# A change to a kernel

A Trainium2 kernel in Tile. Each change is traced through the code before it is run; then its result is given, and at the end why.

## The inputs

From the reference program:

~~~python
D_MODEL = 1024
BATCH = 1
SEQ = 1024
DEPTH = 1
HEAD_DIM = D_MODEL // 16
CONV_HEADS = 6
POOL_GROUPS = 4
SGU_HEADS = 6
CONV_W = CONV_HEADS * HEAD_DIM
POOL_W = POOL_GROUPS * HEAD_DIM
SGU_W = SGU_HEADS * HEAD_DIM
D_MIX = CONV_W + POOL_W + SGU_W
D_IN = 3 * CONV_W + POOL_W + 2 * SGU_W
CONV_K = 3
POOL_WINDOWS = (2, 4, 8, 16)
CHUNK = 128
N_EXPERTS = 32
N_GROUPS = 4
EXPERTS_PER_GROUP = N_EXPERTS // N_GROUPS
TOP_K = 2
D_FF = D_MODEL // 2
ROW_BLOCK = 128
ADA_CHUNKS = 6
DEEPNORM_ALPHA = (2 * DEPTH) ** 0.25
DEEPNORM_BETA = (8 * DEPTH) ** -0.25
LN_EPS = 1e-5
kernel_name = "hybrid_conv_pool_sgu_grouped_moe_deepnorm"
_drawn_inputs = setup_inputs
def setup_inputs(seed: int = 0) -> dict:
    key = jax.random.key(seed)
    ks = jax.random.split(key, 24)
    f32 = jnp.float32
    nrm = lambda k, shape, sc: jax.random.normal(k, shape, f32) * sc
    L, D = DEPTH, D_MODEL
    return {
        "x": nrm(ks[0], (BATCH, SEQ, D), 1.0),
        "c": nrm(ks[1], (BATCH, D), 1.0),
        "w_ada": nrm(ks[2], (L, D, ADA_CHUNKS * D), 0.5 * D ** -0.5),
        "b_ada": nrm(ks[3], (L, ADA_CHUNKS * D), 0.01),
        "w_in": nrm(ks[4], (L, D, D_IN), D ** -0.5),
        "conv_w": nrm(ks[5], (L, CONV_K, CONV_W), CONV_K ** -0.5),
        "conv_b": nrm(ks[6], (L, CONV_W), 0.01),
        "pool_w": nrm(ks[7], (L, POOL_GROUPS, HEAD_DIM, HEAD_DIM), HEAD_DIM ** -0.5),
        "pool_scale": 1.0 + nrm(ks[8], (L, POOL_W), 0.1),
        "sgu_ln_g": 1.0 + nrm(ks[9], (L, SGU_W), 0.01),
        "sgu_ln_b": nrm(ks[10], (L, SGU_W), 0.01),
        "sgu_w": nrm(ks[11], (L, SGU_HEADS, CHUNK, CHUNK), CHUNK ** -0.5),
        "sgu_b": 1.0 + nrm(ks[12], (L, SGU_HEADS, CHUNK), 0.01),
        "w_out": nrm(ks[13], (L, D_MIX, D), DEEPNORM_BETA * D_MIX ** -0.5),
        "ln1_g": 1.0 + nrm(ks[14], (L, D), 0.01),
        "ln1_b": nrm(ks[15], (L, D), 0.01),
        "w_router": nrm(ks[16], (D, N_EXPERTS), D ** -0.5),
        "b_router": nrm(ks[17], (N_EXPERTS,), 0.01),
        "w_gate": nrm(ks[18], (L, N_EXPERTS, D, D_FF), D ** -0.5),
        "w_up": nrm(ks[19], (L, N_EXPERTS, D, D_FF), D ** -0.5),
        "w_down": nrm(ks[20], (L, N_EXPERTS, D_FF, D), DEEPNORM_BETA * D_FF ** -0.5),
        "ln2_g": 1.0 + nrm(ks[21], (L, D), 0.01),
        "ln2_b": nrm(ks[22], (L, D), 0.01),
    }
def setup_inputs(seed=0):
    import zlib
    import numpy as np
    out = dict(_drawn_inputs(seed))
    spreads = {}
    factors = {'b_ada': 3.76,
     'conv_b': 23.793,
     'pool_scale': 6.601,
     'sgu_ln_g': 23.529,
     'sgu_ln_b': 37.513,
     'sgu_b': 25.058,
     'ln1_g': 4.267,
     'ln1_b': 4.443,
     'b_router': 5.821,
     'ln2_g': 170.983,
     'ln2_b': 172.814}
    for name, (base, spread) in spreads.items():
        noise = np.random.default_rng([zlib.crc32(name.encode()), seed]).standard_normal(out[name].shape)
        drawn = base * np.exp(spread * noise) if base else spread * noise
        out[name] = __import__('jax').numpy.asarray(drawn.astype(out[name].dtype))
    for name, factor in factors.items():
        out[name] = (out[name] * factor).astype(out[name].dtype)
    return out
~~~

## The kernel

This version passes the check below. Parts that the changes do not touch are left out, as marked.

~~~python
from contextlib import ExitStack
import concourse.bass as bass
import concourse.tile as tile
from concourse import mybir
from concourse._compat import with_exitstack
F32 = mybir.dt.float32
F32R = mybir.dt.float32r
BF = mybir.dt.bfloat16
I32 = mybir.dt.int32
U32 = mybir.dt.uint32
AF = mybir.ActivationFunctionType
OP = mybir.AluOpType
# ... lines 13 to 15 left out
P = 128
D = 1024
S = 1024
NT = S // P
KD = D // P
# ... lines 21 to 37 left out
def hybrid_trunk(ctx: ExitStack, tc: tile.TileContext, x, c, w_ada, b_ada, w_in, conv_w, conv_b,
# ... lines 39 to 46 left out
    const = ctx.enter_context(tc.tile_pool(name="const", bufs=1))
    rp = ctx.enter_context(tc.tile_pool(name="rp", bufs=NR))
    qp = ctx.enter_context(tc.tile_pool(name="qp", bufs=12))
# ... lines 50 to 56 left out
    def qt(shape, name, dt=F32):
        return qp.tile(shape, dt, tag="q", name=name)
# ... lines 59 to 85 left out
    before = const.tile([P, P], BF, name="before")
    nc.vector.tensor_scalar(before, jp, 0.0, None, op0=OP.is_gt)
    ones = const.tile([P, P], F32, name="ones")
    nc.vector.memset(ones, 1.0)
# ... lines 90 to 116 left out
        ps = tp("pt_ps")
# ... lines 118 to 140 left out
        ps = tp("ws_ps")
# ... lines 142 to 145 left out
    def gate_bias():
        ps = tp("gb_ps")
        for hd in range(6):
            h0 = HD * (hd % 2)
            nc.tensor.matmul(ps[h0:h0 + HD, hd // 2 * P:(hd // 2 + 1) * P], ones[:, 0:HD], wst[:, hd], start=True, stop=True)
# ... lines 151 to 161 left out
    QC = D // 4
# ... lines 163 to 181 left out
    def make_cond(g):
        acc = qt([P, 2, QC], "acc0")
        for k in range(KD):
            w = ada_w[2 * g + k // 4][:, :, k % 4]
            if k == 0:
                nc.vector.tensor_scalar(acc, w, cact[:, 0:1], None, op0=OP.mult)
            else:
                nc.vector.scalar_tensor_tensor(acc, w, cact[:, k:k + 1], acc, op0=OP.mult, op1=OP.add)
# ... lines 190 to 192 left out
        ps = tp("cs_ps")
        for h in range(2):
            for j in range(2):
                nc.tensor.transpose(ps[:, (2 * h + j) * P:(2 * h + j + 1) * P], acc[:, h, j * P:(j + 1) * P], ident)
# ... lines 197 to 205 left out
    nb = len(order)
# ... lines 207 to 211 left out
    def split_in(w):
        wh = qt([P, KD, P], "w_hi", F32R)
        nc.scalar.activation(wh, w, AF.Copy)
# ... lines 215 to 233 left out
    def make_h(half, k):
        ps = tp("xt_ps")
        for j in range(4):
            nc.tensor.transpose(ps[:, j * P:(j + 1) * P], xq[k // 2][:, half, j, k % 2 * P:(k % 2 + 1) * P], ident)
        hf = qt([P, 512], "hf")
        nc.scalar.activation(hf, ps, AF.Identity, scale=cond[:, 1, k:k + 1], bias=cond[:, 0, k:k + 1])
        o = (slice(None), k % 2, slice(half * 512, half * 512 + 512))
        nc.scalar.activation(hh[k // 2][o], hf, AF.Copy)
        nc.vector.tensor_sub(hl[k // 2][o], hf, hh[k // 2][o].bitcast(F32))
    def z_part(wh, wl, ps, k, h):
        rhh = hh[k // 2][:, k % 2, h * 512:(h + 1) * 512]
        rhl = hl[k // 2][:, k % 2, h * 512:(h + 1) * 512]
        nc.tensor.matmul(ps[:, h], wh, rhh, start=k == 0, stop=False)
        nc.tensor.matmul(ps[:, h], wh, rhl, start=False, stop=False)
        nc.tensor.matmul(ps[:, h], wl, rhh, start=False, stop=k == KD - 1)
    y = []
    def put_y(b, write):
        if not y:
            y.extend(rt([P, KD, 2 * P], f"y{i}") for i in range(4))
        for i in range(4):
            write(y[i][:, b], slice(2 * i * P, (2 * i + 2) * P))
    gc_sb, gb_sb, pool_in, mixed = {}, {}, {}, {}
    def conv(b, ps):
        pr = qt([P, S], "prod")
        nc.vector.tensor_mul(pr, ps, gc_sb[b])
        acc = qt([P, S], "conv")
        nc.scalar.activation(acc, pr, AF.Identity, scale=par[:, 22 + b:23 + b], bias=par[:, 25 + b:26 + b])
        for lag in (1, 2):
            q = 22 + b - 3 * lag
            nc.vector.scalar_tensor_tensor(acc[:, lag:], pr[:, :S - lag], par[:, q:q + 1], acc[:, lag:],
                                           op0=OP.mult, op1=OP.add)
        put_y(b, lambda o, sl: nc.vector.tensor_mul(o, acc[:, sl], gb_sb[b][:, sl]))
    def pool(b, ps):
        p0 = qt([P, S], "pool0")
        nc.scalar.activation(p0, ps, AF.Copy)
        means = qt([P, S], "poolm")
        cur, width = p0, 1
        while width < WINS[2 * b + 1]:
            nxt = qt([P, S], "poolw")
            nc.vector.tensor_add(nxt[:, width:], cur[:, width:], cur[:, :S - width])
            nc.scalar.activation(nxt[:, :width], cur[:, :width], AF.Copy)
            cur, width = nxt, 2 * width
            for g in (2 * b, 2 * b + 1):
                if WINS[g] == width:
                    sl = slice(HD * (g % 2), HD * (g % 2) + HD)
                    nc.vector.scalar_tensor_tensor(means[sl], cur[sl], 1.0 / width, p0[sl],
                                                   op0=OP.mult, op1=OP.subtract)
                    nc.vector.tensor_mul(means[sl, :width], cur[sl, :width], rcnt[sl, b, :width])
                    nc.vector.tensor_sub(means[sl, :width], means[sl, :width], p0[sl, :width])
        pool_in[b] = means
    def pool_mix(b):
        ps = zp("pm_ps")
        for h in range(2):
            nc.tensor.matmul(ps[:, h], pw[:, b], pool_in[b][:, h * 512:(h + 1) * 512], start=True, stop=True)
        put_y(3 + b, lambda o, sl: nc.scalar.activation(o, flat(ps)[:, sl], AF.Copy, scale=par[:, 28 + b:29 + b]))
    vt, vn = {}, []
    v_mv = const.tile([P, NT, 2], F32, name="v_mv")
    def v_turn(t):
        ps = tp("v_ps")[:, :SW]
        for b in range(3):
            nc.tensor.transpose(ps[:, b * P:(b + 1) * P], vt[b][:, t * P:(t + 1) * P], ident)
        if t % 4 == 0:
            vn.append(rt([P, 4, SW], f"vn{t // 4}"))
        st = small([P, 6], "v_st")
        nc.vector.bn_stats(st, ps)
        nc.vector.bn_aggr(v_mv[:, t], st)
        nc.scalar.activation(vn[t // 4][:, t % 4], ps, AF.Copy)
    def v_norm(g):
        r = v_mv[:, 4 * g:4 * g + 4, 1]
        nc.scalar.activation(r, r, AF.Sqrt, bias=eps)
        nc.vector.reciprocal(r, r)
        for j in range(4):
            o, mv = vn[g][:, j], v_mv[:, 4 * g + j]
            nc.vector.tensor_scalar(o, o, mv[:, 0:1], mv[:, 1:2], op0=OP.subtract, op1=OP.mult)
    def sgu_mix(j):
        ps = zp("mix_ps")
        for n in range(NT):
            for h in range(2):
                hd = 2 * j + h
                nc.tensor.matmul(ps[h * HD:(h + 1) * HD, n // 4, (n % 4) * P:(n % 4 + 1) * P],
                                 vn[n // 4][:, n % 4, hd * HD:(hd + 1) * HD], wst[:, hd], start=True, stop=True)
        mixed[j] = qt([P, S], "mix")
        nc.vector.scalar_tensor_tensor(
            mixed[j].rearrange("p (n t) -> p n t", t=P), flat(ps).rearrange("p (n t) -> p n t", t=P),
            par[:, 30 + j:31 + j], bs[:, j:j + 1, :].to_broadcast([P, NT, P]), op0=OP.mult, op1=OP.add)
    g2row = const.tile([P, D], F32, name="g2row")
    later = {}
    def ada_rows(acc, i):
        ps = zp("ada_ps")
        for h in range(2):
            nc.tensor.matmul(ps[:, h], ones, acc[:, i * D + h * 512:i * D + (h + 1) * 512], start=True, stop=True)
        return flat(ps)
    def rest_of_ada():
        w = {}
        def load(i):
            if i < 2 * KD:
                j, k = 1 + i // KD, i % KD
                w[i] = rt([P, 2 * D], "ada_w")
                nc.sync.dma_start(w[i], w_ada[k * P:(k + 1) * P, j * 2 * D:(j + 1) * 2 * D])
        def begin(j):
            later[j] = rt([P, 2 * D], "ada_acc")
            nc.gpsimd.memset(later[j], 0.0)
            nc.gpsimd.dma_start(later[j][0:1], b_ada[None, j * 2 * D:(j + 1) * 2 * D])
        begin(1)
        load(0)
        load(1)
        yield
        for i in range(2 * KD):
            if i == KD:
                yield "rows"
                begin(2)
            a = later[1 + i // KD]
            nc.vector.scalar_tensor_tensor(a, w.pop(i), cact[:, i % KD:i % KD + 1], a, op0=OP.mult, op1=OP.add)
            load(i + 2)
            yield
    def rows_first():
        later["g1"] = qt([P, D], "g1row")
        nc.scalar.activation(later["g1"], ada_rows(later[1], 0), AF.Copy)
        later["sh2"] = qt([P, D], "sh2")
        nc.scalar.activation(later["sh2"], ada_rows(later[1], 1), AF.Copy)
    def load_ln1():
        ln1 = later["ln1"] = rt([P, 2, D], "ln1")
        nc.gpsimd.dma_start(ln1[:, 0], bcast(ln1_g[0], D))
        nc.gpsimd.dma_start(ln1[:, 1], bcast(ln1_b[0], D))
    def rows_second():
        ln1 = later["ln1"]
        mod = later["mod"] = rt([P, 2, D], "mod")
        ps = ada_rows(later[2], 0)
        for h in range(2):
            nc.vector.scalar_tensor_tensor(mod[:, h], ps, 1.0, ln1[:, h], op0=OP.add, op1=OP.mult)
        nc.vector.tensor_add(mod[:, 1], mod[:, 1], later["sh2"])
        nc.scalar.activation(g2row, ada_rows(later[2], 1), AF.Copy)
        nc.scalar.activation(ln1, ln1, AF.Copy, scale=ALPHA)
    def finish(i, ps):
        kind, b, _ = order[i]
        if kind in ("gc", "gb", "v"):
            t = qt([P, S], kind)
            nc.scalar.activation(t, flat(ps), AF.Copy)
            {"gc": gc_sb, "gb": gb_sb, "v": vt}[kind][b] = t
        elif kind == "xc":
            conv(b, flat(ps))
        elif kind == "p":
            pool(b, flat(ps))
        else:
            put_y(5 + b, lambda o, sl: nc.vector.tensor_mul(o, flat(ps)[:, sl], mixed[b][:, sl]))
    ysp = {}
    def split_y(t, k0=0, k1=KD):
        if k0 == 0:
            ysp[t] = qt([P, KD, P], "y_hi", F32R), qt([P, KD, P], "y_lo", F32R)
        hi, lo = (v[:, k0:k1] for v in ysp[t])
        v = y[t // 2][:, k0:k1, t % 2 * P:(t % 2 + 1) * P]
        nc.scalar.activation(hi, v, AF.Copy)
        nc.vector.tensor_sub(lo, v, hi.bitcast(F32))
    woh, wol, wo_raw = [], [], []
    def load_wo(i):
        h, k = divmod(i, 4)
        w = qt([P, 2, 512], "wo_raw")
        nc.sync.dma_start(w, w_out[2 * k * P:(2 * k + 2) * P, h * 512:(h + 1) * 512].rearrange("(k p) n -> p k n", p=P))
        nc.vector.tensor_mul(w, w, later["g1"][:, None, h * 512:(h + 1) * 512].to_broadcast([P, 2, 512]))
        wo_raw.append(w)
    def split_wo(i):
        if i % 2 == 0:
            woh.append(rt([P, 4, 512], "woh", F32R))
            wol.append(rt([P, 4, 512], "wol", F32R))
        sl = slice(i % 2 * 2, i % 2 * 2 + 2)
        nc.scalar.activation(woh[-1][:, sl], wo_raw[i], AF.Copy)
        nc.vector.tensor_sub(wol[-1][:, sl], wo_raw[i], woh[-1][:, sl].bitcast(F32))
    zs3 = [zp("z_ps") for _ in range(3)]
    steps = [(h, k) for g in range(4) for h in range(2) for k in (2 * g, 2 * g + 1)]
    wq_split = {}
    def split_wq(g):
        hi, lo = qt([P, 2, 3 * P], "wq_hi", F32R), qt([P, 2, 3 * P], "wq_lo", F32R)
        nc.scalar.activation(hi, wq[g], AF.Copy)
        nc.vector.tensor_sub(lo, wq[g], hi.bitcast(F32))
        wq_split[g] = hi, lo
    def first_blocks(s):
        h, k = steps[s]
        hi, lo = wq_split[k // 2]
        for i in range(3):
            z_part(hi[:, k % 2, i * P:(i + 1) * P], lo[:, k % 2, i * P:(i + 1) * P], zs3[i], k, h)
    ada_steps = rest_of_ada()
    for _ in make_cond(0):
        pass
    load_quarter(3)
    split_wq(0)
    ahead = make_cond(1)
    for s in range(16):
        g, j = divmod(s, 4)
        make_h(*steps[s])
        for _ in range(2):
            next(ahead, None)
        if s:
            first_blocks(s - 1)
        if j == 2:
            for _ in ahead:
                pass
            if g < 3:
                split_wq(g + 1)
            if g < 2:
                ahead = make_cond(g + 2)
    raw[3] = load_in(3)
    raw[4] = load_in(4)
    first_blocks(15)
    sw_raw = load_params()
    next(ada_steps)
    split[3] = split_in(raw.pop(3))
    for i in range(3):
        finish(i, zs3[i])
    split[4] = split_in(raw.pop(4))
    raw[5] = load_in(5)
    clear_table()
    between = {(3, k): [lambda t=k: v_turn(t)] for k in range(KD)}
    between[4, 1] = [lambda: turn_ws(sw_raw, 0)]
    between[4, 4] = [lambda: turn_ws(sw_raw, 1)]
    between[5, 1] = [gate_bias]
    for b in range(2):
        between[nb - 3 + b, 3] = [lambda b=b: pool_mix(b)]
    between[nb - 2, 5] = [rows_second]
    for k in range(6):
        between.setdefault((nb - 1, k | 1), []).append(lambda k=k: split_wo(k))
    between[nb - 1, 5].append(lambda: split_y(0, 0, KD - 1))
    rows_due = None
    for i in range(3, nb):
        kind, b, _ = order[i]
        if i + 3 < nb:
            raw[i + 3] = load_in(i + 3)
        if i >= nb - 2:
            for k in range(4):
                load_wo(4 * (i - nb + 2) + k)
        if i == nb - 4:
            load_ln1()
        if kind == "u":
            sgu_mix(b)
        ps = zp("z_ps")
        for k in range(KD):
            for h in range(2):
                z_part(split[i][0][:, k], split[i][1][:, k], ps, k, h)
            for f in between.get((i, k), ()):
                f()
        del split[i]
        finish(i, ps)
        if i + 2 < nb:
            split[i + 2] = split_in(raw.pop(i + 2))
        if i in (3, 4):
            v_norm(i - 3)
        if rows_due == i:
            rows_first()
        for _ in range(2):
            if rows_due is None or i > rows_due:
                if next(ada_steps, None) == "rows":
                    rows_due = i + 1
                    break
    split_y(0, KD - 1, KD)
    for k in range(6, KD):
        split_wo(k)
    xres = {}
    def load_x(i):
        xres[i] = rt([P, 2, D], "x_res")
        nc.sync.dma_start(xres[i], x[2 * i * P:(2 * i + 2) * P].rearrange("(a p) d -> p a d", p=P))
    FIXED, BIG, DOUBLE, HALF = 4, 16, 4, P // 2
    PAIRS = (NE - BIG) // 2
    items = [(n,) for n in range(FIXED)]
    rest = [n for n in range(FIXED, BIG) if n != DOUBLE]
    rest.insert(1, DOUBLE)
    pairs = [(BIG + 2 * j, BIG + 2 * j + 1) for j in range(PAIRS)]
    for kind in "PBPBB" * 3 + "BPBBP":
        items.append((rest.pop(0),) if kind == "B" else pairs.pop(0))
    perm = const.tile([P, NE], I32, name="perm")
    place_of = {}
    def expert(n):
        if n not in place_of:
            place_of[n] = bass.ds(nc.sync.value_load(perm[0:1, n:n + 1], min_val=0, max_val=NE - 1), 1)
        return place_of[n]
    chunks, part_of = [], []
    for m in range(len(items) + 1):
        steps_ = [(w, h, m) for h in range(2) for w in (w_gate, w_up)] if m < len(items) else []
        at_ = 2 if m == 1 else len(steps_)
        steps_[at_:at_] = [(w_down, h, m - 1) for h in range(2)] if m else []
        for w, h, i in steps_:
            part = 1 + part_of[-1] if part_of else 0
            chunks += [(w, n, h) for n in items[i]]
            part_of += [part] * len(items[i])
    WHOLE = {items[0][0]} | set(range(BIG, NE))
    split_needed = [n not in WHOLE for _, n, _ in chunks]
    loaded = []
    over = {}
    def any_chunk(w, h, parts):
        t = parts[0]
        a = w.shape[1] // P // 2
        nc.gpsimd.indirect_dma_start(
            out=t, out_offset=None, in_=w.rearrange("e (p h a) n -> (e p h) (a n)", p=P, h=2, a=a),
            in_offset=bass.IndirectOffsetOnAxis(ap=over["w"][:, h:h + 1], axis=0))
        return split_tile(*parts)
    def load_chunk(queue=nc.sync):
        i = len(loaded)
        if i == len(chunks):
            return
        w, n, h = chunks[i]
        at = w[n:n + 1] if n < FIXED else w[expert(n)]
        t = rt([P, 2048], "w_raw")
        if w is w_down and n == EARLY:
            ld = queue.dma_start(t, at.rearrange("o (b p a) n -> p (o b) (a n)", b=2, p=P)[:, h])
        else:
            ld = queue.dma_start(t, at.rearrange("o (p a) n -> p (o a n)", p=P)[:, h * 2048:(h + 1) * 2048])
        if flow.last is not None:
            tc.add_manual_dep(ld.ins, flow.last.ins.name, mybir.DependencyInfo(
                mybir.DependencyClass.Sync, mybir.DependencyReason.DATA), reason="a short queue of loads")
        loaded.append(t)
        flow.used += 1
    def split_tile(w, wh=None, wl=None, later=False):
        if wh is None:
            wh = rt([P, 2048], "wh", F32R)
        nc.scalar.activation(wh, w, AF.Copy)
        if wl is None:
            wl = rt([P, 2048], "wl", F32R)
        def rest():
            nc.vector.tensor_sub(wl, w, wh.bitcast(F32))
        if later:
            return (wh, wl), rest
        rest()
        return wh, wl
    hrows, hts, bases = {}, {}, {}
    def project(t, ps, steps):
        hi, lo = ysp[t]
        for k, h in steps:
            wh, wl = (w[2 * h + k // 4][:, k % 4] for w in (woh, wol))
            nc.tensor.matmul(ps[:, h], hi[:, k], wh, start=k == 0, stop=False)
            nc.tensor.matmul(ps[:, h], hi[:, k], wl, start=False, stop=False)
            nc.tensor.matmul(ps[:, h], lo[:, k], wh, start=False, stop=k == KD - 1)
    def residual(t, ps):
        z = qt([P, D], "z1")
        st = small([P, 4], "n1_st", bufs=3)
        nm, sd = st[:, 1:2], st[:, 2:3]
        nc.vector.scalar_tensor_tensor(z, xres[t // 2][:, t % 2], ALPHA, flat(ps), op0=OP.mult, op1=OP.add,
# ... lines 568 to 572 left out
        mod = later["mod"]
# ... lines 574 to 581 left out
    def store_base(t):
        (z, st), ln1 = bases.pop(t), later["ln1"]
        nc.vector.scalar_tensor_tensor(z, z, st[:, 1:2], ln1[:, 0], op0=OP.add, op1=OP.mult)
        nc.vector.scalar_tensor_tensor(z, z, st[:, 2:3], ln1[:, 1], op0=OP.mult, op1=OP.add)
# ... lines 586 to 594 left out
    slot = const.tile([P, P], BF, name="slot")
    nc.gpsimd.iota(slot, pattern=[[1, P]], base=0, channel_multiplier=0, allow_small_or_imprecise_dtypes=True)
# ... lines 597 to 604 left out
    def route_turn(t):
        h = hrows.pop(t)
        ht = qt([P, KD, P], "h2t")
        for g in range(2):
# ... lines 609 to 611 left out
            nc.scalar.activation(ht[:, 4 * g:4 * g + 4], ps.rearrange("p (a b) -> p a b", b=P), AF.Copy)
# ... lines 613 to 616 left out
    def route_logits(t):
        ht = hts.pop(t)
        ps = tp("lt_ps")[:, :P]
# ... lines 620 to 624 left out
        nc.scalar.activation(lgt[t], ps, AF.Copy)
    def route_sum(t):
        ps = tp("lg_ps")[:, :NE]
        nc.tensor.matmul(ps, lgt.pop(t), stack, start=True, stop=True)
# ... lines 629 to 632 left out
    def route_pick(g):
        n = len(g)
        lg = logits.pop(g)[:, :n]
# ... lines 636 to 685 left out
        at = half[:, 6 * n1:6 * n1 + 2 * GT * P].rearrange("p (i q) -> p i q", q=P)
        picks[g] = oh, ef, mask, pay, who, at
    def route_place(g):
        n = len(g)
        oh, ef, mask, pay, who, at = picks.pop(g)
        ps = tp("pos_ps")[:, :GT * NE].rearrange("p (n e) -> p n e", e=NE)[:, :n]
# ... lines 692 to 708 left out
        at, who = places[g][2:]
        ps = tp("tab_ps")[:, :NE]
# ... lines 711 to 717 left out
    def route_store(g):
        n = len(g)
        di, pay = places.pop(g)[:2]
# ... lines 721 to 734 left out
    def take(later=False):
# ... lines 736 to 740 left out
        return split_tile(loaded[i], later=later)
    def fill(reserve, queue=nc.sync):
        while (len(loaded) < len(chunks) and slots_used() + reserve < NR and
               (not flow.gone or len(loaded) - flow.gone < max(AHEAD, NR - len(loaded) // FADE))):
            load_chunk(queue)
    def parts_gone(last, n):
        flow.last = last
        for i in range(flow.gone, flow.gone + n):
            ready.pop(0)
            flow.used -= 1 + split_needed[i]
        flow.gone += n
        now = part_of[flow.gone] if flow.gone < len(chunks) else 0
        while (flow.taken < len(loaded) and part_of[flow.taken] - now < flow.lead and
               (not split_needed[flow.taken] or slots_used() + 1 < NR)):
            ready.append(take())
        fill(2)
    def keep_warm(n):
        ps = zp("warm_ps")
        for _ in range(n):
            nc.tensor.matmul(ps[:, 0], ident, g2row[:, 0:512], start=True, stop=True)
    EARLY = items[0][0]
    SIDES = (slice(0, HALF), slice(HALF, P))
    bound = S - 1
    early = {}
    def gather(idx, dst, rows=S):
        nc.gpsimd.indirect_dma_start(
            out=dst[0:idx.shape[0]], out_offset=None, in_=hrow[0:rows],
            in_offset=bass.IndirectOffsetOnAxis(ap=idx, axis=0), bounds_check=rows - 1, oob_is_err=False)
    def early_gather():
        at = early["ids"] = const.tile([HALF, 1], I32, name="early_ids")
        nc.vector.tensor_copy(at, tabf[0:HALF, EARLY:EARLY + 1])
        x_ = early["x"] = qt([P, D], "x_e")
        nc.scalar.activation(x_[0:HALF], g2row[0:HALF], AF.Copy, scale=0.0)
        gather(at, x_, GROUPS[-1][0] * P)
    def early_pad():
        ps = tp("pad_ps")
        nc.tensor.matmul(ps[:, 0:1], ones_b, seen[:, EARLY:EARLY + 1], start=True, stop=True)
        pad = small([1, 1], "e_pad", bufs=1)
        nc.vector.tensor_scalar(pad, ps[0:1, 0:1], float(HALF), 0.0, op0=OP.subtract, op1=OP.min)
        nc.vector.tensor_sub(seen[0:1, EARLY:EARLY + 1], seen[0:1, EARLY:EARLY + 1], pad)
    def early_turn():
        x_ = early.pop("x")
        xt = early["xt"] = qt([P, KD, HALF], "x_te")
        ps = tp("xe_ps")
        for j in range(KD):
            nc.tensor.transpose(ps[:, j * HALF:(j + 1) * HALF], by_row(x_, KD)[0:HALF, j], ident[0:HALF, 0:HALF])
        nc.scalar.activation(xt.rearrange("p a b -> p (a b)"), ps, AF.Copy)
    def gate_up_half(xt, ps, k, m, w):
        for k in range(k, k + 4):
            for i, sl in enumerate(SIDES):
                c0 = (k % 4) * 512 + i * 2 * P
                last = nc.tensor.matmul(ps[sl, m, 0:2 * P], xt[:, k], w[:, c0:c0 + 2 * P],
                                        start=k == 0, stop=k == KD - 1)
        return last
    def swiglu_half(ps):
        gh = qt([P, 2, 2 * P], "m_ghe")
        nc.scalar.activation(gh[:, 0], ps[:, 0, 0:2 * P], AF.Silu)
        nc.vector.tensor_mul(gh[:, 1], gh[:, 0], ps[:, 1, 0:2 * P])
        return gh[:, 1]
    def turn_half(h):
        ps = tp("mhe_ps")
        for j in range(2):
            nc.tensor.transpose(ps[:, j * P:(j + 1) * P], by_row(h, 2)[:, j], ident)
        ht = qt([P, 2, P], "m_hte")
        nc.scalar.activation(ht.rearrange("p a b -> p (a b)"), ps[:, 0:2 * P], AF.Copy)
        return ht
    def down_half(ht, ps, i, w):
        for a in range(2):
            for j, sl in enumerate(SIDES):
                last = nc.tensor.matmul(ps[sl, 0], ht[:, a, SIDES[i]], w[:, a * D + j * 512:a * D + j * 512 + 512],
                                        start=a + i == 0, stop=a + i == 2)
        return last
    def half_lists(v):
        ps = tp("hl_ps")
        for j in range(2):
            for sl in SIDES:
                nc.tensor.matmul(ps[sl, j:j + 1], ident[:, SIDES[j]], v, start=True, stop=True)
        return ps[:, 0:2]
    GU_ORDER = ((0, 0), (0, 1), (4, 0), (4, 1))
    load_x(0)
    load_x(1)
    for t in range(NT):
        ps = zp("o_ps")
        ks = [(k, h) for h in range(2) for k in range(KD)]
        project(t, ps, ks[:2])
        if t >= 2:
            route_logits(t - 2)
        if t + 1 < NT:
            split_y(t + 1)
        if t in (5, 7):
            route_place(GROUPS[(t - 5) // 2])
        project(t, ps, ks[2:5])
        if t >= 2:
            route_sum(t - 2)
        if t in (4, 6):
            route_pick(GROUPS[(t - 4) // 2])
        project(t, ps, ks[5:8])
        if t == NT - 1:
            load_chunk()
            load_chunk()
        project(t, ps, ks[8:12])
        if t == NT - 1:
            load_chunk()
            load_chunk()
        if t in (5, 7):
            route_list(GROUPS[(t - 5) // 2])
            if t == NT - 1:
                early_gather()
                early_pad()
            route_store(GROUPS[(t - 5) // 2])
        project(t, ps, ks[12:14])
        if t:
            route_turn(t - 1)
            store_base(t - 1)
        project(t, ps, ks[14:])
        if t in (1, 3):
            load_x(2 + t // 2)
        if t == NT - 1:
            flow.others = 3
            fill(0)
            xg = [qt([P, D], f"xg{i}") for i in range(3)]
        residual(t, ps)
        if 0 < t < NT - 1:
            load_chunk()
    flow.others = 1
    fill(0)
    route_logits(NT - 2)
    load_table(AF.Exp)
    route_sum(NT - 2)
    route_turn(NT - 1)
    store_base(NT - 1)
    flow.others = 0
    fill(0)
    route_logits(NT - 1)
    early_turn()
    route_sum(NT - 1)
    early["ps"] = zp("gu_ps")
    for i in range(3):
        gate_up_half(early["xt"], early["ps"], *GU_ORDER[i], loaded[i])
    route_pick(GROUPS[-1])
    load_table(AF.Silu)
    for g in xg:
        nc.scalar.activation(g, g2row, AF.Copy, scale=0.0)
    route_place(GROUPS[-1])
    gate_up_half(early["xt"], early["ps"], *GU_ORDER[3], loaded[3])
    route_list(GROUPS[-1])
    early["h"] = swiglu_half(early["ps"])
    left = const.tile([P, 2, NE], F32, name="left")
    trips = const.tile([P, NE], F32, name="trips")
    trip_i = const.tile([P, 1], I32, name="trip_i")
    rowbase = const.tile([P, 3], F32, name="rowbase")
    nc.gpsimd.iota(rowbase[:, 0:2], pattern=[[1, 2]], base=0, channel_multiplier=2,
                   allow_small_or_imprecise_dtypes=True)
    nc.gpsimd.iota(rowbase[:, 2:3], pattern=[[0, 1]], base=0, channel_multiplier=NE,
                   allow_small_or_imprecise_dtypes=True)
    work = qt([P, 8, P], "ranking")
    tie = work[:, 0, 0:NE]
    tie_c = const.tile([P, 1], F32, name="tie_c")
    eid_c = const.tile([P, 1], F32, name="eid_c")
    nc.gpsimd.iota(tie, pattern=[[-1, NE]], base=NE - 1, channel_multiplier=0, allow_small_or_imprecise_dtypes=True)
    nc.gpsimd.memset(tie[:, 0:FIXED], 0.0)
    nc.gpsimd.iota(tie_c, pattern=[[0, 1]], base=NE - 1, channel_multiplier=-1, allow_small_or_imprecise_dtypes=True)
    nc.gpsimd.iota(eid_c, pattern=[[0, 1]], base=0, channel_multiplier=1, allow_small_or_imprecise_dtypes=True)
    place_ids = const.tile([P, NE], I32, name="place_ids")
    wts = const.tile([P, NE], F32, name="wts")
    pair_ids = const.tile([P, PAIRS], I32, name="pair_ids")
    pair_wts = const.tile([P, PAIRS], F32, name="pair_wts")
    upper_ids = const.tile([P, PAIRS], I32, name="upper_ids")
    nc.gpsimd.memset(upper_ids, NOID)
    onto = work[0:NE, 0, NE:2 * NE]
    place_f = work[:, 0, 2 * NE:3 * NE]
    def rank_experts():
        ps = tp("cnt_ps")
        nc.tensor.matmul(ps[:, 0:NE], ones_b, seen, start=True, stop=True)
        nc.tensor.matmul(ps[0:NE, NE:NE + 1], seen, ones_b[:, 0:1], start=True, stop=True)
        cnt = work[:, 0, 3 * NE:]
        nc.vector.tensor_copy(cnt, ps[:, 0:NE])
        key = work[:, 1, 0:NE]
        nc.vector.scalar_tensor_tensor(key, cnt, float(NE), tie, op0=OP.mult, op1=OP.add)
        for n in range(FIXED):
            nc.vector.memset(key[:, n:n + 1], float((4 * S + FIXED - n) * NE))
# ... lines 922 to 931 left out
        nc.vector.scalar_tensor_tensor(scr, key[0:NE], key_c, ones[0:NE, 0:NE], op0=OP.is_gt, op1=OP.mult, accum_out=rank)
# ... lines 933 to 937 left out
    def place_experts(cnt, diag):
        ps = tp("perm_ps")
        nc.tensor.matmul(ps[:, 0:2 * NE], ones[0:NE], diag.rearrange("e i n -> e (i n)"), start=True, stop=True)
        nc.vector.tensor_copy(perm, ps[:, 0:NE])
        at = small([P, 1], "o_at")
# ... lines 943 to 947 left out
        nc.vector.scalar_tensor_tensor(cap, cap, float(P), two, op0=OP.add, op1=OP.add)
# ... lines 949 to 958 left out
        ps = tp("lt_ps")
# ... lines 960 to 964 left out
        ps = tp("ls_ps")
# ... lines 966 to 974 left out
        ps = tp("sh_ps")
# ... lines 976 to 991 left out
        at = small([P, 1], "o_at")
# ... lines 993 to 1003 left out
        at = small([P, 1], "o_at")
# ... lines 1005 to 1031 left out
    def turn_part(e, src, g):
# ... lines 1033 to 1037 left out
        ps = tp("xg_ps")
# ... lines 1039 to 1041 left out
        nc.scalar.activation(o, ps, AF.Copy)
# ... lines 1043 to 1046 left out
    def gate_up_part(e, ps, k, m, part):
        hi, lo = xs[e]
        wh, wl = part
# ... lines 1050 to 1077 left out
    def turn_h(e):
        h = hs.pop(e)
        ps = tp("mh_ps")
        for j in range(KF):
            nc.tensor.transpose(ps[:, j * P:(j + 1) * P], by_row(h, KF)[:, j], ident)
        if is_whole(e):
            ht = qt([P, KF, P], "m_ht")
            nc.scalar.activation(ht.rearrange("p a b -> p (a b)"), ps, AF.Copy)
# ... lines 1086 to 1088 left out
        nc.scalar.activation(hi.rearrange("p a b -> p (a b)"), ps, AF.Copy)
        nc.vector.tensor_sub(lo.rearrange("p a b -> p (a b)"), ps, hi.rearrange("p a b -> p (a b)").bitcast(F32))
        return hi, lo
    def down_part(hl_, ps, i, part):
        hi, lo = hl_
        wh, wl = part
# ... lines 1095 to 1104 left out
    def give(ps, wgt, places):
        o = qt([P, D], "m_o")
        nc.vector.scalar_tensor_tensor(o, flat(ps), wgt, g2row, op0=OP.mult, op1=OP.mult)
# ... lines 1108 to 1111 left out
    def scale_half(ps):
        o = qt([P, D // 2], "m_oe")
        for i, sl in enumerate(SIDES):
            nc.vector.tensor_mul(o[sl], ps[sl, 0], g2row[sl, i * 512:(i + 1) * 512])
        return o
    def give_half(ps, j):
        nc.vector.tensor_copy(half_wts, half_lists(tab.bitcast(F32)[:, EARLY, 1:2]))
        for i, o in enumerate((early.pop("o"), scale_half(ps))):
# ... lines 1120 to 1145 left out
    ht = turn_half(early.pop("h"))
# ... lines 1147 to 1162 left out
    steps_between = {
        (0, 0): lambda: entries(over.pop("at")),
# ... lines 1165 to 1167 left out
        (0, 3): lambda: lists.append(sort_lists(lists.pop(), place_ids, pair_ids)),
        (1, 0): lambda: shift_pairs(lists.pop(), pair_ids, upper_ids),
        (1, 1): tab_weights,
        (1, 2): lambda: lists.append(sort_lists(lists.pop(), wts, pair_wts)),
        (1, 3): lambda: shift_pairs(lists.pop(), pair_wts),
    }
    done = []
    for m in range(len(items)):
        nxt = m + 1 < len(items)
        now = [b for b in seq if b[0] == m]
        ps = [zp("gu_ps") for _ in now]
# ... lines 1179 to 1191 left out
        def down(blocks, turned, between=None):
# ... lines 1193 to 1195 left out
            for i in range(2):
# ... lines 1197 to 1200 left out
                if i == 0 and between:
                    between()
# ... lines 1203 to 1215 left out
        if m:
            turned = [turn_half(hs.pop(b)) if m == 1 else turn_h(b) for b in done]
# ... lines 1218 to 1249 left out
        ps = zp("gu_ps")
# ... lines 1251 to 1273 left out
    def mean(t):
        scr = qt([P, D], "scr")
        nc.scalar.activation(scr, zt[t // 2][:, t % 2], AF.Copy, scale=-1.0 / D, accum_out=mv2[:, t, 0:1])
# ... lines 1277 to 1316 left out
~~~

## The check

Each version is built for the chip and then run in the instruction-level simulator with its race detector on. The run must end, and the outputs must be finite and agree with the reference within bounds. A version can fail by a data race, a semaphore race, a deadlock, NaN or inf, wrong values, a read of memory that it has not written, or a refusal by the build. The simulator fills memory that was never written with NaN and refuses most reads of bytes that still belong to an earlier tile. Tile gives a tile its slot at its first write; tiles of one tag take their slots in the order in which the code first writes them, while other ready work may be reordered; a deadlock over slots is found when the kernel is built.

## Change 1, to the kernel above

~~~diff
--- before.py
+++ after.py
@@ -318,10 +318,20 @@
             par[:, 30 + j:31 + j], bs[:, j:j + 1, :].to_broadcast([P, NT, P]), op0=OP.mult, op1=OP.add)
     g2row = const.tile([P, D], F32, name="g2row")
     later = {}
-    def ada_rows(acc, i):
+    ones_r = const.tile([P, P], F32R, name="ones_r")
+    nc.scalar.activation(ones_r, ones, AF.Copy)
+    acc_parts = {}
+    def split_acc(j, i):
+        part = acc_parts[j, i] = [qt([P, D], n, F32R) for n in ("ada_hi", "ada_lo")]
+        v = later[j][:, i * D:(i + 1) * D]
+        nc.scalar.activation(part[0], v, AF.Copy)
+        nc.vector.tensor_sub(part[1], v, part[0].bitcast(F32))
+    def ada_rows(j, i):
+        part = acc_parts.pop((j, i))
         ps = zp("ada_ps")
         for h in range(2):
-            nc.tensor.matmul(ps[:, h], ones, acc[:, i * D + h * 512:i * D + (h + 1) * 512], start=True, stop=True)
+            for n in range(2):
+                nc.tensor.matmul(ps[:, h], ones_r, part[n][:, h * 512:(h + 1) * 512], start=n == 0, stop=n == 1)
         return flat(ps)
     def rest_of_ada():
         w = {}
@@ -348,9 +358,11 @@
             yield
     def rows_first():
         later["g1"] = qt([P, D], "g1row")
-        nc.scalar.activation(later["g1"], ada_rows(later[1], 0), AF.Copy)
+        nc.scalar.activation(later["g1"], ada_rows(1, 0), AF.Copy)
+        split_acc(1, 1)
+    def rows_more():
         later["sh2"] = qt([P, D], "sh2")
-        nc.scalar.activation(later["sh2"], ada_rows(later[1], 1), AF.Copy)
+        nc.scalar.activation(later["sh2"], ada_rows(1, 1), AF.Copy)
     def load_ln1():
         ln1 = later["ln1"] = rt([P, 2, D], "ln1")
         nc.gpsimd.dma_start(ln1[:, 0], bcast(ln1_g[0], D))
@@ -358,11 +370,13 @@
     def rows_second():
         ln1 = later["ln1"]
         mod = later["mod"] = rt([P, 2, D], "mod")
-        ps = ada_rows(later[2], 0)
+        ps = ada_rows(2, 0)
         for h in range(2):
             nc.vector.scalar_tensor_tensor(mod[:, h], ps, 1.0, ln1[:, h], op0=OP.add, op1=OP.mult)
         nc.vector.tensor_add(mod[:, 1], mod[:, 1], later["sh2"])
-        nc.scalar.activation(g2row, ada_rows(later[2], 1), AF.Copy)
+    def rows_third():
+        nc.scalar.activation(g2row, ada_rows(2, 1), AF.Copy)
+        ln1 = later["ln1"]
         nc.scalar.activation(ln1, ln1, AF.Copy, scale=ALPHA)
     def finish(i, ps):
         kind, b, _ = order[i]
@@ -448,7 +462,9 @@
     between[5, 1] = [gate_bias]
     for b in range(2):
         between[nb - 3 + b, 3] = [lambda b=b: pool_mix(b)]
-    between[nb - 2, 5] = [rows_second]
+    between[nb - 2, 0] = [lambda: split_acc(2, 0)]
+    between[nb - 2, 3] = [rows_second, lambda: split_acc(2, 1)]
+    between[nb - 2, 6] = [rows_third]
     for k in range(6):
         between.setdefault((nb - 1, k | 1), []).append(lambda k=k: split_wo(k))
     between[nb - 1, 5].append(lambda: split_y(0, 0, KD - 1))
@@ -478,10 +494,13 @@
             v_norm(i - 3)
         if rows_due == i:
             rows_first()
+        if rows_due == i - 1:
+            rows_more()
         for _ in range(2):
             if rows_due is None or i > rows_due:
                 if next(ada_steps, None) == "rows":
                     rows_due = i + 1
+                    split_acc(1, 0)
                     break
     split_y(0, KD - 1, KD)
     for k in range(6, KD):
~~~

### Trace

1. The hunks in order.
 - `ada_rows` region: adds const tile `ones_r` [P, P] F32R (512 bytes a partition), the dict `acc_parts`, and `split_acc(j, i)`, which takes two "q" tiles. `ada_rows(j, i)` now issues four F32R matmuls into one zp tile in place of two F32 ones.
 - `rows_first` keeps g1 and calls `split_acc(1, 1)`. The new `rows_more` makes sh2.
 - `rows_second` keeps the `mod` part. The new `rows_third` writes g2row and scales ln1.
 - The `between` table: keys (nb-2, 0), (nb-2, 3) and (nb-2, 6) are assigned; (nb-2, 5) is dropped.
 - The main loop: `rows_more` runs when `rows_due == i - 1`, and `split_acc(1, 0)` runs where rows_due is set.

2. Is `ones_r` legal and written before use? `nc.scalar.activation(ones_r, ones, AF.Copy)` follows `nc.vector.memset(ones, 1.0)` in program order, and Tile tracks that dependency. It is an SBUF to SBUF write by ScalarE. The moving operand `part[n]` is F32R, as are the operands in `z_part`, so both operands share a dtype. The vector subtract reads `part[0].bitcast(F32)` and writes `part[1]`, the same form as `split_in` and `split_y` produce. Every operand is in a memory its engine can reach.

3. Is the matmul group right? For each h, n=0 has start=True, stop=False and n=1 has start=False, stop=True. `ps[:, h]` is 512 fp32, which is one bank. The Trainium skill says a first matmul clears the written bits of the whole bank and later ones accumulate where the bit is set. Groups h=0 and h=1 lie in different banks and follow each other, so hi plus lo is summed correctly. The ones are exact and hi + lo restores the accumulator closely, so the values are close to the old ones.

4. Does the first row sequence hold? Block count: D_IN = 3*384 + 256 + 2*384 = 2176, and 2176 / 128 = 17, so nb should be 17 with 128-wide blocks (the line building `order` is left out). One `next` is spent before the loop. Trips i=3, 4, 5 and 6 spend two each, covering ada steps 0 to 7. At i=7 the first `next` returns "rows", so rows_due = 8, `split_acc(1, 0)` runs and the trip breaks. All eight products into `later[1]` have been written by then.
 At i=8 `rows_first` pops (1, 0), writes g1, and makes (1, 1). At i=9 `rows_due == i - 1` holds, so `rows_more` pops (1, 1). `begin(2)` comes after that, on the `next` at i=9. Every `acc_parts` key exists before its pop.

5. Does the second sequence find finished data? Steps 8 and 9 run at i=9, 10 and 11 at i=10, 12 and 13 at i=11, 14 and 15 at i=12. `later[2]` is complete well before i=15 = nb-2. At (15, 0) comes `split_acc(2, 0)`, at (15, 3) `rows_second` then `split_acc(2, 1)`, and at (15, 6) `rows_third`. `load_ln1` ran at i = nb-4 = 13. `rows_second` reads unscaled ln1, and `rows_third` scales it afterwards, the same order as before. These close.

6. Could the 12 "q" slots lock? About the time of (15, 0) the live ones visible are g1, sh2, four wo_raw, hi and lo for blocks 15 and 16, a possible mix tile, and a pool-means tile if one is still held. That is 11 or 12, so the new pair may have to wait. What would free a slot: the `z_part` matmuls of block 15 finish with `split[15]`. They depend on neither ada_hi nor ada_ps, and other ready work may pass the blocked rows. The wait therefore has an exit. The `load_in` lines and the full `order` are left out, so the exact count stays open, but no cycle shows in the printed lines.

7. Which keys of `between` are already taken when the new lines assign? Immediately above stands
 `for b in range(2): between[nb - 3 + b, 3] = [lambda b=b: pool_mix(b)]`.
 For b=0 the key is (14, 3). For b=1 it is (nb - 2, 3) = (15, 3).
 The new line `between[nb - 2, 3] = [rows_second, lambda: split_acc(2, 1)]` is a plain assignment to (15, 3), not a `setdefault(...).append`. It discards the list holding `pool_mix(1)`. The old line used key (nb-2, 5), which did not meet it. Keys (15, 0) and (15, 6) meet nothing in the printed table.

8. Does anything else call `pool_mix(1)`? Its only printed caller is that loop. `pool(1, ps)` merely stores `pool_in[1] = means`. So `put_y(3 + b, ...)` with b=1, that is `put_y(4, ...)`, never runs. The other writers of y are `put_y(b)` for conv (blocks 0, 1, 2), `put_y(3)` from `pool_mix(0)`, and `put_y(5 + b)` for u (5, 6, 7). Block 4 of all four y tiles, `y[i][:, 4]`, has no writer.

9. Who reads it? At (nb-1, 5) `split_y(0, 0, KD - 1)` runs with k0=0, k1=7: `v = y[0][:, 0:7, 0:P]`, and `nc.scalar.activation(hi, v, AF.Copy)` reads `y[0][:, 4, 0:128]`. Every later `split_y(t + 1)` reads k=4 for its own tile, and `project` multiplies it into every output row. The read is on the path on any schedule.

10. What is in those bytes? y comes from `rt`, the rp pool, first written at the first `put_y`. By then rp has served, as far as visible, `vn`, `ada_w` and `ada_acc`, and probably the many tiles of the opening phase (their lines are left out). The y slots are then most likely recycled, so block 4's bytes still belong to an earlier tile and the read is refused. If a slot is fresh, the bytes are the NaN fill of unwritten memory, and the copy reads memory never written. Both are the same defect; NaN in an output would only be its consequence.

11. Weighing. The row split itself, its arithmetic and its ordering stand up. The "q" slots are tight but show no cycle. The certain fault is the overwritten entry (15, 3), which loses `pool_mix(1)` and leaves y block 4 unwritten before `split_y(0, 0, KD - 1)` reads it. A slot deadlock at the build is a lesser possibility, and NaN as the reported form another. The forecast is a failure by a read of memory this version never wrote.

Verdict before the run: it reads memory that it has not written, or goes out of bounds (chance of passing: 3 in 100).

### Result

The version deadlocked.

~~~text
DeadlockException: Deadlock detected!
Tile ada_lo_1580 (needed by I-1582, InstTensorTensor from kernel.py::328) is waiting for a slot of tag 'q' of pool 'qp' (bufs=12); all of that tag's slots are held by ada_hi_1579, g1row_1089, mix_1570, sh2_1157, w_hi_1454, w_hi_1537, w_lo_1456, w_lo_1539, wo_raw_1541, wo_raw_1544, wo_raw_1547, wo_raw_1550.
If the tiles on a line above must be live at the same time, raise bufs= for their tag or give some of them another tag.
  line 1332, in kernel: with tile.TileContext(nc) as tc:
~~~

## Trying a fix

I-1582 is the subtract of `split_acc(2, 0)` at key (15, 0). Twelve slots are held: g1row, sh2, mix_1570, the hi and lo of blocks 15 and 16, four wo_raw and ada_hi_1579; ada_lo_1580 is a thirteenth. g1row, block 16's pair and wo_raw serve block 16; mix, block 15's pair and sh2 have later uses in block 15, some behind the rows' own matmuls. The new key set this off. Step 7's loss of `pool_mix(1)` hid one more holder, its means. The pairs need slots freed by earlier code. `later[2]` is complete after trip 12 and ln1 is requested in trip 13, so block nb - 3, before any wo_raw, has room. Moving all three keys there also leaves `pool_mix(1)` on (15, 3).

~~~diff
--- before.py
+++ after.py
@@ -463,7 +463,7 @@
     for b in range(2):
         between[nb - 3 + b, 3] = [lambda b=b: pool_mix(b)]
-    between[nb - 2, 0] = [lambda: split_acc(2, 0)]
-    between[nb - 2, 3] = [rows_second, lambda: split_acc(2, 1)]
-    between[nb - 2, 6] = [rows_third]
+    between[nb - 3, 4] = [lambda: split_acc(2, 0)]
+    between[nb - 3, 5] = [rows_second, lambda: split_acc(2, 1)]
+    between[nb - 3, 7] = [rows_third]
     for k in range(6):
         between.setdefault((nb - 1, k | 1), []).append(lambda k=k: split_wo(k))
~~~

At (14, 4) the likely holders are g1row, sh2, two weight pairs, one pool mean and a mix: eight, or nine with a raw load. The pair makes at most eleven, and is used up before the next pair. Block 15 then holds eleven without sh2. (14, 3) and (15, 3) keep both pool mixes, so all of y is written. The risk is `mod` taking its rp slot one block earlier, with NR and `order` left out; the finished `ada_w` tiles should cover it. Chance of passing: 84 in 100.

The patched version passed the check.

The run confirms that the order of slots closes at the build and that the outputs agree, in the simulator and not on a chip. The patch cures the fault and keeps the F32R split. The sentence "The new key set this off" says too much: at the old key (15, 5) the same eleven older tiles would still have later uses in the code, so the added pair would be too much there as well. It gives up distance between split and use, and `mod` is written a block earlier. The holders at (14, 4) were a guess at left-out lines. Neither the slot move nor the restored `pool_mix(1)` was tested alone.

## Why change 1 failed

The rule that decides, where the later matmuls keep code order, is that first writes of a tag follow code order and each needs a free slot. It comes from the check's statement and the message. A slot whose last reader stands behind a reader of the waiting tile cannot be counted on. That the later matmuls of the block kept code order is the likely reason why its weights stayed held, and is not printed.

Before the change `ada_rows` read `later[2]` directly, so the second rows asked for no slot of `q` at all.

The second fault has its own rule: a plain assignment to a key of `between` replaces the list that stands there.

On a chip. The build stops while the instructions are being ordered, so no program exists and nothing reaches a chip.

The trace in hindsight. Step 6 went wrong. It reached "11 or 12" live tiles, then closed on "other ready work may pass the blocked rows". It assumed that block 15's k=4 to k=7 matmuls would run past the `ada_rows(2, 0)` matmuls placed at k=3, and did not follow each holder to its last reader.

The printed `rows_second` showed sh2 waiting on the very rows that need the pair. Step 11 repeated that the slots show no cycle and ranked the deadlock below the read of unwritten memory; that was wrong too.

Step 6 left open whether a pool-means tile was still held. The message does not list one, which fits steps 7 and 8: with `pool_mix(1)` dropped, no read holds that tile.

The outcome of that dropped entry was never run, because the build stops first. The patched version does not have it, since `rows_second` sits at `between[nb - 3, 5]` and leaves (15, 3) alone.

To carry over. When a change adds tiles to a shared, fixed-slot tag, list every live holder at that point and follow each to its last reader, asking whether that reader waits on the new tile or stands in the code behind a reader of it.
